# A change to a kernel

A Trainium2 kernel in raw Bass. Each change is traced through the code before it is run; then its result is given, and at the end why.

## The inputs

From the reference program:

~~~python
D_MODEL = 1024
BATCH = 1
SEQ = 256
DEPTH = 1
DEC_BATCH = 8
DEC_SEQ = 1
PAST_LEN = 2048
PAGE_SIZE = 128
C_CONF = D_MODEL
CONF_GROUPS = 16
K_CONF = 31
D_INNER = D_MODEL
SSM_HEAD_DIM = 64
N_SSM_HEADS = D_INNER // SSM_HEAD_DIM
N_SSM_GROUPS = 4
D_STATE = 128
K_SSM = 4
CHUNK = 128
CONV_DIM = D_INNER + 2 * N_SSM_GROUPS * D_STATE
D_MIX = C_CONF + D_INNER
IN_COLS = 2 * C_CONF + D_INNER + CONV_DIM + N_SSM_HEADS
N_EXPERT_GROUPS = 4
EXPERTS_PER_GROUP = 4
N_EXPERTS = N_EXPERT_GROUPS * EXPERTS_PER_GROUP
TOP_K = 2
D_FF_EXPERT = D_MODEL // 2
PLE_DIM = 256
EPS = 1e-6
kernel_name = 'hybrid_conv_ssd_hmoe_step'
~~~

The reference program's inputs, by name, type and shape:

~~~text
x_prompt: float32 [1, 256, 1024]
x_sample: float32 [8, 1, 1024]
p_prompt: float32 [1, 1, 256, 256]
p_sample: float32 [1, 8, 1, 256]
state_conf_conv: float32 [1, 8, 30, 1024]
state_ssm_conv: float32 [1, 8, 3, 2048]
state_ssm: float32 [1, 8, 16, 64, 128]
g_mix: float32 [1, 1024]
w_in: float32 [1, 1024, 5136]
conf_dw_w: float32 [1, 31, 1024]
conf_dw_b: float32 [1, 1024]
conf_ln_g: float32 [1, 1024]
conf_ln_b: float32 [1, 1024]
ssm_conv_w: float32 [1, 4, 2048]
ssm_conv_b: float32 [1, 2048]
dt_bias: float32 [1, 16]
a_log: float32 [1, 16]
d_skip: float32 [1, 16]
ssm_norm_g: float32 [1, 1024]
w_out: float32 [1, 2048, 1024]
g_ffn: float32 [1, 1024]
w_rg: float32 [1, 1024, 4]
b_rg: float32 [1, 4]
w_re: float32 [1, 1024, 16]
b_re: float32 [1, 16]
w_gate_e: float32 [1, 16, 1024, 512]
w_up_e: float32 [1, 16, 1024, 512]
w_down_e: float32 [1, 16, 512, 1024]
g_ple: float32 [1, 1024]
w_ple_gate: float32 [1, 1024, 1024]
w_ple: float32 [1, 256, 1024]
g_final: float32 [1024]
~~~

## The kernel

This version passes the check below. Parts that the changes do not touch are left out, as marked.

~~~python
from contextlib import ExitStack
import math
import numpy as np
import concourse.bass as bass
from concourse import mybir
ALU = mybir.AluOpType
ACT = mybir.ActivationFunctionType
AX = mybir.AxisListType
F32 = mybir.dt.float32
I32 = mybir.dt.int32
P = 128
D = 1024
KD = D // P
NPR = 256
NSM = 8
T = NPR + NSM
KC = 31
# ... lines 18 to 21 left out
NX = 16
# ... lines 23 to 32 left out
MOER = 12
AHEAD = 4
NWIN = 20
NWOUT = 8
PLE_FIRST = 6
MOE_SLOT = [8, 4, 5, 6, 7, 9, 10, 11, 3, 0, 1, 2]
W_IN_ORDER = [(c[0], int(c[1])) for c in "g0 x0 x1 g1 x2 x3 g2 g3 x4 x5 g4 g5 x6 x7 g6 g7 z0 z1 z2 z3".split()]
PE_CONV = [4, 5, 6, 7]
SEQ = [(kind, i, q) for kind, i in W_IN_ORDER[:16] for q in range(2)]
SEQ += [("c", 4, 0), ("c", 5, 0), ("z", 0, 0), ("z", 0, 1), ("c", 6, 0), ("z", 1, 0), ("c", 7, 0), ("z", 1, 1)]
SEQ += [("z", i, q) for i in (2, 3) for q in range(2)]
POS = {item: n for n, item in enumerate(SEQ)}
NFIRST = 32
NSEQ = len(SEQ)
# ... lines 47 to 53 stand in the diff
PRM = {}
_at = 0
for _n, _w in (("g_mix", 8), ("conv_b", 8), ("ln_g", 8), ("ln_b", 8), ("ssm_g", 8), ("g_ffn", 8), ("g_ple", 8),
               ("g_final", 8), ("d_skip", 8), ("xconv_b", 16), ("conv_w", 8 * KC), ("xconv_w", 16 * KS)):
    PRM[_n] = (_at, _w)
    _at += _w
NPRM = _at
def build(nc, xT, pT, w_in, w_dt, w_out, w_moe, w_router, b_router, w_pleg, w_ple, params, hparams,
          conf_s, ssm_s, state_s, yT, conf_p_out, ssm_p_out, h_p_out, conf_s_out, ssm_s_out, h_s_out):
    with ExitStack() as ctx:
        def sb(name, shape, dt=F32):
            return ctx.enter_context(nc.sbuf_tensor(name, shape, dt))
        def sem(name):
            return ctx.enter_context(nc.semaphore(name))
# ... lines 68 to 71 left out
        ident = sb("ident", [P, P])
# ... lines 73 to 78 left out
        glu = sb("glu", [P, KD, KC - 1 + NPR])
        cat = sb("cat", [P, 2 * KD, T])
        xraw = sb("xraw", [P, NX, KS - 1 + NPR])
        xraw_s = sb("xraw_s", [P, NX, KS, NSM])
        xbc = sb("xbc", [P, NX, T])
# ... lines 84 to 101 left out
        glu_s = scratch[:, 10240:12224].rearrange("p (j k b) -> p j k b", j=KD, k=KC)
# ... lines 103 to 107 left out
        bc_keep = prod[0:64, 0:P]
        bc_cols = prod[:, P:P + 64]
        bbc = glu[:, :, :].rearrange("p a b -> p (a b)")[:, 0:2048].rearrange("p (q b n) -> p q b n", q=2, b=NSM)
# ... lines 111 to 124 left out
        c0 = glu[:, :, :].rearrange("p a b -> p (a b)")
# ... lines 126 to 128 left out
        before = c0[:, 896:1024]
# ... lines 130 to 145 left out
        base, ps_both, q_both, gs_both = [small(807 + 6 * i, 2, 3) for i in range(4)]
        gs1, gs2 = [small(825 + 3 * i, 3, 1) for i in range(2)]
        over = small(831, 2, 3, MAXQ - 1)
        mc = r0[:, 871:872]
        nr = r0[:, 872:873]
        iota4 = r0[:, 873:877]
        iota16 = r0[:, 877:893]
        limits = r0[:, 893:893 + MAXQ - 1]
        rs_tok = r0[:, 900:903]
        wr = c0[:, 1152:1408].rearrange("p (k n) -> p k n", k=KD)
        br = c0[:, 1408:1428]
        logit_f = c0[:, 1432:1432 + T]
        raw = c0[:, 1696:1696 + T]
        tokid = c0[:, 1960:1963]
# ... lines 160 to 166 stand in the diff
        pt = btok[:, :, :, :].rearrange("p c g n -> p (c g n)")[:, 0:2 * T].rearrange("p (k n) -> p k n", k=2)
        w_ple_k = [hst[:, :], cbm[:, :, :, :].rearrange("p c g n -> p (c g n)")]
        pw = cat[:, 8:16, :]
        sg = a0[:, 0:4 * T].rearrange("p (q n) -> p q n", q=4)
        rs_gate = a0[:, 4 * T:5 * T]
# ... lines 172 to 179 stand in the diff
        tile = lambda x: x.rearrange("p (k n) -> p k n", k=4)
        ahead = [tile(flat(cat[:, 0:8, :])[:, 0:SLOT]), tile(flat(u[:, :, :])[:, 0:SLOT]), tile(a0[:, D:D + SLOT]), None]
        ahead_parts = [w_k.rearrange("p (k n) -> p k n", k=2) for w_k in w_ple_k]
        def par(name, i=0, n=None):
            a, w = PRM[name]
            return prm[:, a + i:a + i + (1 if n is None else n)]
        in_x = [sem(f"in_x{i}") for i in range(2)]
        in_small, in_conv, in_wr, in_p = [sem("in_" + n) for n in
            ("params", "conv_states", "router", "ple")]
        in_st = [sem(f"in_state{i}") for i in range(STATES)]
        consts = sem("consts")
        mix_loaded = [sem(f"mix_loaded{i}") for i in range(MIXR)]
        sq_ready = sem("sq_ready")
        stat_ready = sem("stat_ready")
# ... lines 194 to 197 left out
        glu_ready = sem("glu_ready")
# ... lines 199 to 204 left out
        xconv_done = sem("xconv_done")
        xbc_ready = sem("xbc_ready")
# ... lines 207 to 214 left out
        htok_ready = sem("htok_ready")
        xtok_psum = sem("xtok_psum")
        xtok_ready = sem("xtok_ready")
        btok_psum = sem("btok_psum")
        btok_ready = sem("btok_ready")
        cb_psum = sem("cb_psum")
        cb_ready = sem("cb_ready")
        bc_psum = sem("bc_psum")
# ... lines 223 to 231 left out
        rows_kept = sem("rows_kept")
# ... lines 233 to 267 left out
        moe_loaded = [sem(f"moe_loaded{i}") for i in range(MOER)]
        y_done = [sem(f"y_done{o}") for o in range(2)]
        ahead_loaded = sem("ahead_loaded")
        moe_used = [sem(f"moe_used{i}") for i in range(MOER - 1)] + [y_done[1]]
        gate_done, up_done = moe_used[3], moe_used[7]
        silu_ready = sem("silu_ready")
        hid_ready = sem("hid_ready")
        hidt_psum = sem("hidt_psum")
        hidt_ready = sem("hidt_ready")
        selt_psum = sem("selt_psum")
        selt_ready = sem("selt_ready")
        ytok_ready = [sem(f"ytok_ready{o}") for o in range(2)]
        sc_psum = sem("sc_psum")
        sc_added = sem("sc_added")
# ... lines 282 to 288 stand in the diff
        pw_ready = sem("pw_ready")
        ple_loaded = [sem(f"ple_loaded{i}") for i in range(4)]
        gate_psum = sem("gate_psum")
        gate_scaled = sem("gate_scaled")
        gate_sig = sem("gate_sig")
        h_ple = sem("h_ple")
        yo_ready = sem("yo_ready")
        sq_sum = sem("sq_sum")
        gained = sem("gained")
        block = ctx.enter_context(nc.Block())
        @block.sync
        def _(sp):
            def read(n):
                if n < NWIN:
                    sp.wait_ge(proj_ready, SLOT_DONE[n])
                elif n < NWIN + NWOUT // 2:
                    sp.wait_ge(out_used, n - NWIN + 1)
                else:
                    sp.wait_ge(o_psum, 2 * (n - NWIN - NWOUT // 2) + 2)
            for i in range(2):
                sp.dma_start(h[:, 4 * i:4 * i + 4, :], xT[:, 4 * i:4 * i + 4, :]).then_inc(in_x[i], 16)
            def spread_taps():
                for g in range(4):
                    n = min(8, KC - 8 * g)
                    for i in range(4):
# ... lines 314 to 332 stand in the diff
                s = MOE_SLOT[j]
                if s < MIXR:
                    read(last_user[s])
                elif s == 3:
                    sp.wait_ge(proj_ready, POS["c", 7, 0] + 1)
                elif s >= 9:
                    sp.wait_ge(ycat_ready, NG)
                    sp.wait_ge(out_conf, 32)
                    sp.wait_ge(y_s_ready, KD)
                elif s == 8:
                    sp.wait_ge(y_s_ready, KD)
                else:
                    sp.wait_ge(out_h_s, 16 * KD)
                    sp.wait_ge(y_s_ready, KD)
                    sp.wait_ge(proj_ready, POS["c", 7, 0] + 1)
                sp.dma_start(ring[:, s, :], w_moe[0, j]).then_inc(moe_loaded[j], 16)
            for n in range(NWIN + NWOUT):
                if n == MIXR:
                    sp.wait_ge(consts, 1)
                    spread_taps()
                if n >= MIXR:
# ... lines 354 to 360 stand in the diff
            for j in range(9, MOER):
                load_first(j)
            def load_ahead(j):
                sp.dma_start(ahead[j], w_moe[1, j].rearrange("p (k n) -> p k n", k=4)).then_inc(ahead_loaded, 16)
            sp.wait_ge(o_psum, KD)
            load_ahead(0)
            sp.wait_ge(utok_ready, 2)
            sp.dma_start(u_rows[0:NPR, :].rearrange("(t p) n -> p t n", t=2), utok[:, 0:2, :]).then_inc(u_stored, 16)
            sp.wait_ge(utok_ready, 3)
            sp.dma_start(u_rows[NPR:T, :], utok[0:NSM, 2, :]).then_inc(u_stored, 16)
            sp.wait_ge(utok_psum, 3)
            load_ahead(1)
            sp.wait_ge(u_stored, 32)
# ... lines 374 to 406 left out
        def _(pool):
            g = nc.gpsimd
            g.memset(ident[:, :], 0.0)
# ... lines 410 to 415 left out
            g.memset(glu[:, :, 0:KC - 1], 0.0)
            g.memset(xraw[:, :, 0:KS - 1], 0.0).then_inc(pool_self, 1)
            pool.wait_ge(pool_self, 1)
            g.affine_select(out=ident[:, :], in_=ident[:, :], compare_op=ALU.not_equal, fill=1.0, base=0,
# ... lines 420 to 423 left out
            g.tensor_tensor(fold[:, :], ident[:, 0:32], ident[:, 32:64], ALU.add)
            g.tensor_tensor(taps[:, 0, 0, 0, :], ident[:, 64:96], ident[:, 96:128], ALU.add).then_inc(pool_self, 1)
# ... lines 426 to 428 left out
            pool.dma_start(glu_s[:, :, 0:KC - 1, :], conf_s).then_inc(in_conv, 16)
# ... lines 430 to 442 left out
            def make_taps(q):
                pool.wait_ge(taps_loaded, 16 * 16)
                if q >= 2:
                    pool.wait_ge(proj_ready, POS["c", PE_CONV[q - 2], 0] + 1)
                w = tap_w[:, q].rearrange("p i r -> p (i r)")
                g.tensor_tensor(taps[:, q % 2].rearrange("p i r m -> p (i r) m"),
                                w.unsqueeze(2).to_broadcast([P, 32, 32]), fold[:, :].unsqueeze(1).to_broadcast([P, 32, 32]),
                                ALU.mult).then_inc(taps_ready, 1)
            pool.wait_ge(in_conv, 32)
            for j in range(KD):
                if j == 2:
                    pool.wait_ge(hrow_ready, 1)
                    pool.dma_start(acs_rows[:, :], hs[:, 3, 0:NPR]).then_inc(rows_stored, 16)
                pool.wait_ge(proj_evac, POS["g", j, 1] + 1)
                g.tensor_tensor(glu[:, j, KC - 1:], asg[:, 0, j % 2, 0:NPR], asg[:, 1, j % 2, 0:NPR], ALU.mult)
                g.tensor_tensor(glu_s[:, j, KC - 1, :], asg[:, 0, j % 2, NPR:T], asg[:, 1, j % 2, NPR:T],
                                ALU.mult).then_inc(glu_ready, 1)
                if 3 <= j < 5:
                    make_taps(j - 3)
                if j == 6:
# ... lines 463 to 470 stand in the diff
            def spread_b(gr):
                pool.dma_start(bbc[:, gr % 2], bc_rows[gr].unsqueeze(0).to_broadcast([P, NSM, P])).then_inc(b_loaded[gr % 2], 16)
# ... lines 473 to 489 stand in the diff
                    spread_b(i // 2 + 2)
                if i in (3, 5):
                    pool.wait_ge(y_s_ready, i - 1)
                    spread_c(i // 2 + 1)
            pool.wait_ge(st_ready, 2 * NG)
            pool.dma_start(h_p_out, hst[:, :]).then_inc(out_h_p, 16)
            pool.wait_ge(ln_n, 4)
            pool.wait_ge(out_conf, 32)
            g.memset(wr[:, :, 20:32], 0.0)
            pool.dma_start(wr[:, :, 0:20], w_router).then_inc(in_wr, 16)
            pool.wait_ge(in_wr, 16)
            g.tensor_tensor(wr[:, :, 0:20], wr[:, :, 0:20], par("g_ffn", 0, KD).unsqueeze(2).to_broadcast([P, KD, 20]),
                            ALU.mult)\
# ... lines 503 to 533 left out
        def _(act):
# ... lines 535 to 571 left out
            def evacuate(n):
                kind, i, q = SEQ[n]
                bank = BANK[n]
                if kind == "g" and i >= 2:
                    act.wait_ge(glu_ready, i - 1)
                act.wait_ge(proj_ready, n + 1)
                if kind == "g":
                    ins = a.activation(asg[:, q, i % 2, :], ps[:, bank, 0:T], ACT.Sigmoid if q else ACT.Copy)
                elif kind == "x":
                    a.activation(xraw[:, 2 * i + q, KS - 1:], ps[:, bank, 0:NPR], ACT.Copy)
                    ins = a.activation(xraw_s[:, 2 * i + q, KS - 1, :], ps[:, bank, NPR:T], ACT.Copy)
                elif kind == "c":
                    ins = a.activation(cat[:, i, 0:NPR], ps[:, bank, 0:NPR], ACT.Identity, bias=par("conv_b", i))
                else:
                    ins = a.activation(zs[:, 2 * i + q, :], ps[:, bank, 0:T], ACT.Copy if n < Z_SILU else ACT.Silu)
                ins.then_inc(proj_evac, 1)
            act.wait_ge(pool_self, 1)
            for s in range(16):
                evacuate(2 * s)
                evacuate(2 * s + 1)
# ... lines 592 to 612 left out
            def decode(i):
# ... lines 614 to 616 left out
                for b in range(NSM):
                    at = state[:, i % STATES, b, :]
                    a.activation(at, at, ACT.Copy, scale=chd[:, i, 8 + b:9 + b])
                act.wait_ge(b_loaded[i // 2 % 2], 16 * (i // 4 + 1))
                if i == 2:
                    act.wait_ge(conv_s_done, 1)
                if i >= 3:
                    act.wait_ge(snew_ready, i - 2)
                for b in range(NSM):
                    ins = a.activation(outer[i % 3][:, b, :], bbc[:, i // 2 % 2, b, :], ACT.Copy, scale=dtx[:, i, b:b + 1])
                ins.then_inc(outer_ready, 1)
            for m in range(0, NX, 2):
                act.wait_ge(xconv_done, m // 2 + 1)
                a.activation(xbc[:, m:m + 2, 0:NPR], xbc[:, m:m + 2, 0:NPR], ACT.Silu).then_inc(xbc_ready, 1)
            act.wait_ge(xconv_done, NX // 2 + 1)
            act.wait_ge(conv_done, KD - len(PE_CONV))
            a.activation(xbc[:, 0:KD, NPR:T], xbc[:, 0:KD, NPR:T], ACT.Silu)
            a.activation(bc_cols.rearrange("p (m b) -> p m b", m=8), xbc[:, KD:NX, NPR:T], ACT.Silu).then_inc(xbc_ready, 1)
            act.wait_ge(rows_stored, 16)
# ... lines 636 to 652 stand in the diff
                    if i + 1 >= NG:
                        exp_carry(i + 1)
                    if i + 3 < 2 * NG:
                        spread(i + 3)
                if i == 6:
                    act.wait_ge(proj_evac, Z_SILU)
                    z0 = zs[:, 0:6, :]
                    a.activation(z0, z0, ACT.Silu)
                decode(i)
                for n in AFTER_ITEM[i]:
                    evacuate(n)
            load_table(ACT.Ln)
            for gr in range(NG):
                act.wait_ge(ycat_ready, gr + 1)
# ... lines 667 to 678 left out
            a.activation(glu[:, :, 0:T], cat[:, 0:8, :], ACT.Square).then_inc(ln_sq, 1)
# ... lines 680 to 688 left out
            for c in range(KD):
                act.wait_ge(o_added, c + 1)
                square(2, c, sq2)
                a.activation(u[:, c, :], h[:, c, :], ACT.Copy, scale=par("g_ffn", c)).then_inc(u_ready, 1)
            root(2, rs_ffn)
            act.wait_ge(logt_psum, 2)
            a.activation(rs_tok[:, 0:2], ps[:, 0, 300:302], ACT.Copy)
            link(a.activation(rs_tok[0:NSM, 2:3], ps[0:NSM, 0, 302:303], ACT.Copy))
            def keep_rows(t):
                tn = TOK[t][1]
                act.wait_ge(utok_psum, t + 1)
                a.activation(utok[0:tn, t, :].rearrange("p (b n) -> p b n", b=2), ps[0:tn, 2 + 2 * t:4 + 2 * t, :],
                             ACT.Copy, scale=rs_tok[0:tn, t:t + 1]).then_inc(utok_ready, 1)
# ... lines 702 to 706 left out
            for j in range(KD):
# ... lines 708 to 710 left out
                if j == PLE_FIRST:
                    act.wait_ge(xg_psum, 1)
                    a.activation(xg.rearrange("p (b c) n -> p b (c n)", b=2), ps[:, 5:7, :], ACT.Copy).then_inc(xg_ready, 1)
                act.wait_ge(pw_psum, j + 1)
                a.activation(pw[:, j, :], ps[:, 3 + j % 2, 0:T], ACT.Copy).then_inc(pw_ready, 1)
# ... lines 716 to 719 left out
            with act.Fori(1, end) as step:
# ... lines 721 to 723 left out
                a.activation(hidt, ps[:, 2, :].rearrange("p (k n) -> p k n", k=4), ACT.Copy).then_inc(hidt_ready, 1)
                for o in range(2):
                    act.wait_ge(y_done[o], step)
                    a.activation(ysb[:, 4 * o:4 * o + 4].rearrange("p c n -> p (c n)"), ps[:, 3 + o, :], ACT.Copy)\
                        .then_inc(ytok_ready[o], 1)
                act.wait_ge(xg_psum, step + 1)
                a.activation(xg.rearrange("p (b c) n -> p b (c n)", b=2), ps[:, 5:7, :], ACT.Copy).then_inc(xg_ready, 1)
            load_table(ACT.Ln)
            for c in range(KD):
                act.wait_ge(sc_added, added + c + 1)
                a.activation(u[:, c, :], h[:, c, :], ACT.Copy, scale=par("g_ple", c)).then_inc(u_ready, 1)
            root(3, rs_gate)
            load_table(ACT.Sigmoid)
            for j in range(KD):
# ... lines 738 to 741 left out
                if j:
                    act.wait_ge(h_ple, j)
                    square(4, j - 1, cat)
                    a.activation(yo[:, j - 1, :], h[:, j - 1, :], ACT.Copy, scale=par("g_final", j - 1))\
# ... lines 746 to 748 left out
            a.activation(yo[:, KD - 1, :], h[:, KD - 1, :], ACT.Copy, scale=par("g_final", KD - 1)).then_inc(gained, 1)
            root(4)
        @block.tensor
        def _(pe):
            mm = nc.tensor.matmul
            tr = nc.tensor.transpose
# ... lines 755 to 781 left out
            def project(n):
                kind, i, q = SEQ[n]
                if BEFORE[n] >= 0:
                    pe.wait_ge(proj_evac, BEFORE[n] + 1)
                if kind == "c":
                    x = PE_CONV.index(i)
                    pe.wait_ge(taps_ready, x + 1)
                    pe.wait_ge(x4_loaded[x % 2], 4 * 16 * (x // 2 + 1))
                    for r in range(8):
                        for b in range(4):
                            ins = mm(ps[32 * b:32 * b + 32, BANK[n], 0:NPR], taps[:, x % 2, b, r, :],
                                     x4[:, x % 2, b, r:r + NPR], start=(r == 0), stop=(r == 7))
                    ins.then_inc(proj_ready, 1)
                    return
                s = W_IN_ORDER.index((kind, i))
                if q == 0:
                    pe.wait_ge(mix_loaded[s % MIXR], 16 * (s // MIXR + 1))
                wv = ring[:, s % MIXR, :].rearrange("p (k n) -> p k n", k=KD)
                for k in range(KD):
                    ins = mm(ps[:, BANK[n], 0:T], wv[:, k, q * P:(q + 1) * P], u[:, k, :],
                             start=(k == 0), stop=(k == KD - 1))
                ins.then_inc(proj_ready, 1)
            def item(i):
# ... lines 805 to 811 stand in the diff
                else:
                    pe.wait_ge(cb_ready, i + 1)
                for r in range(4):
                    hd = 4 * gr + r
                    q = (r % 2) * HD
                    o = ps[q:q + HD, bank, (r // 2) * P:(r // 2 + 1) * P]
                    mm(o, xdt[:, c, hd * HD:(hd + 1) * HD], mexp[:, i % 2, r, :], start=True, stop=(c == 0))
                    if c == 1:
                        mm(o, hst[:, hd * HD:(hd + 1) * HD], ea[:, r, :], start=False, stop=True)
                mm(ps[:, bank, 256:512], btok[:, c, gr, :], xdec[:, c, gr * 256:(gr + 1) * 256],
                   start=True, stop=True).then_inc(y_psum, 1)
            for n in range(NFIRST):
                project(n)
            pe.wait_ge(hrow_ready, 2)
            for v, row in enumerate((2, 1, 0)):
                for c in range(2):
                    ins = tr(ps[:, 7, (2 * v + c) * NH:(2 * v + c + 1) * NH], hs[:, row, c * Q:(c + 1) * Q],
                             ident[0:NH, 0:NH])
            for hd in range(NH):
                j, q = hd // 2, HD * (hd % 2)
                ins = mm(ps[q:q + HD, 7, P + 16 * j:P + 16 * j + 16], ident[0:NH, hd:hd + 1].to_broadcast([NH, HD]),
# ... lines 833 to 868 stand in the diff
                    project(n)
            pe.wait_ge(conv_done, KD - len(PE_CONV))
            pe.wait_ge(proj_evac, NSEQ)
            pe.wait_ge(conv_s_done, 1)
            pe.wait_ge(ea_ready, NG)
            pe.wait_ge(dif_ready, 2 * NG)
            mean_of(cat, 7, mean_k).then_inc(ln_stat, 1)
            pe.wait_ge(rows_kept, 1)
            pe.wait_ge(y_ready, 2 * NG)
            pe.wait_ge(st_ready, 2 * NG)
            for gr in range(NG):
                pe.wait_ge(gsq_ready, gr + 1)
                mean_of(u, 3 + gr, mean_g, n0=2 * gr, n=2).then_inc(gstat, 1)
            def w_out_half(n, hf):
                s = NWIN + 4 * hf + n // 2
                pe.wait_ge(mix_loaded[s % MIXR], 16 * (s // MIXR + 1))
                wv = ring[:, s % MIXR, :].rearrange("p (k n) -> p k n", k=KD)
                for k in range(KD):
                    if n == 0:
                        pe.wait_ge(a_out_ready if hf else m_out_ready, k + 1)
                    ins = mm(ps[:, n, 0:T], wv[:, k, (n % 2) * P:(n % 2 + 1) * P], cat[:, 8 * (1 - hf) + k, :],
                             start=(hf == 0 and k == 0), stop=(hf == 1 and k == KD - 1))
                    if k == KD - 1 and n % 2 and hf == 0:
                        ins.then_inc(out_used, 1)
                return ins
            for n in range(KD):
# ... lines 895 to 897 left out
                if n == 2:
                    pe.wait_ge(ln_sq, 1)
                    mean_of(glu, 7, mean_k).then_inc(ln_stat, 1)
# ... lines 901 to 912 left out
            def turn_tokens(t):
                t0, tn = TOK[t]
                for j in range(KD):
                    pe.wait_ge(u_ready, KD + j + 1)
                    ins = tr(ps[0:tn, 2 + 2 * t + j // 4, (j % 4) * P:(j % 4 + 1) * P], u[:, j, t0:t0 + tn], ident[:, :])
# ... lines 918 to 924 left out
            for t, (t0, tn) in enumerate(TOK):
                ins = mm(ps[0:tn, 0, 300 + t:301 + t], rs_ffn[:, t0:t0 + tn], ident[:, 0:1], start=True, stop=True)
# ... lines 927 to 955 left out
            def turn_rows():
                for c in range(KD):
                    ins = tr(ps[:, 5 + c // 4, (c % 4) * P:(c % 4 + 1) * P], xgt[:, c * P:(c + 1) * P], ident[:, :])
# ... lines 959 to 985 left out
            def expert_step(step, landed, gate_tiles, behind):
# ... lines 987 to 990 left out
                for gu in range(2):
# ... lines 992 to 996 left out
                    for hf in range(2):
                        for k in range(4):
                            for e in range(2):
                                j = 4 * gu + 2 * hf + e
# ... lines 1001 to 1006 left out
                                ins = mm(ps[e * CAP:(e + 1) * CAP, gu, :], xg[:, 4 * hf + k, e * CAP:(e + 1) * CAP],
                                         wk, start=(hf == 0 and k == 0), stop=(hf == 1 and k == 3))
# ... lines 1009 to 1014 left out
                for k in range(4):
                    ins = tr(ps[:, 2, k * P:(k + 1) * P], hid[:, k * P:(k + 1) * P], ident[:, :])
# ... lines 1017 to 1022 left out
                for hf in range(2):
                    for k in range(2):
                        for o in range(2):
                            for e in range(2):
                                j = 8 + 2 * hf + e
# ... lines 1028 to 1030 left out
                                ins = mm(ps[e * CAP:(e + 1) * CAP, 3 + o, :], hidt[:, 2 * hf + k, e * CAP:(e + 1) * CAP],
                                         wv[:, k, o * 512:(o + 1) * 512], start=(hf == 0 and k == 0),
                                         stop=(hf == 1 and k == 1))
                                if k == 1 and o == 1:
                                    ins.then_inc(moe_used[j], 1)
                                elif k == 1 and hf == 1 and e == 1:
                                    ins.then_inc(y_done[0], 1)
                pe.wait_ge(selw_ready, step)
                for t, (t0, tn) in enumerate(TOK):
                    ins = tr(ps[:, 2, t0:t0 + tn], selw[0:tn, t, :], ident[0:tn, 0:tn])
# ... lines 1041 to 1067 left out
        def _(dve):
# ... lines 1069 to 1112 left out
            def decode_conv_x():
                dve.wait_ge(in_conv, 32)
                pr = cbm[:, 0, 0:2, :].rearrange("p a (m k b) -> p (a m) k b", m=4, k=KS)
                xw = par("xconv_w", 0, NX * KS).rearrange("p (m k) -> p m k", m=NX)
# ... lines 1117 to 1120 left out
                v.tensor_tensor(xbc[:, :, NPR:T], xbc[:, :, NPR:T],
                                par("xconv_b", 0, NX).unsqueeze(2).to_broadcast([P, NX, NSM]), ALU.add)\
                    .then_inc(xconv_done, 1)
            cw = par("conv_w", 0, KD * KC)
            def decode_conv():
                dve.wait_ge(glu_ready, KD)
                prod_s = scratch[:, 6200:6200 + KD * KC * NSM]
                link(v.tensor_tensor(prod_s.rearrange("p (a b) -> p a b", b=NSM),
                                     glu_s.rearrange("p j k b -> p (j k) b"),
                                     cw.unsqueeze(2).to_broadcast([P, KD * KC, NSM]), ALU.mult))
                link(v.tensor_reduce(cat[:, 0:KD, NPR:T], prod_s.rearrange("p (j k b) -> p j b k", j=KD, k=KC), AX.X,
# ... lines 1132 to 1135 left out
            def conv_x(m):
                dve.wait_ge(proj_evac, POS["x", m // 2, 1] + 1)
                if m:
                    dve.wait_ge(xconv_done, m // 2)
# ... lines 1140 to 1152 left out
                ins.then_inc(xconv_done, 1)
            at_tap = [0, 0]
            def conv(j, k0, k1):
                if k0 == 0:
                    dve.wait_ge(glu_ready, j + 1)
                    if j:
                        dve.wait_ge(conv_done, j)
                for k in range(k0, k1):
                    src, w, q = glu[:, j, k:k + NPR], par("conv_w", j * KC + k), k % 2
# ... lines 1162 to 1169 left out
                if k1 == KC:
                    dve.wait_ge(dve_self, at_tap[0])
                    v.tensor_tensor(cat[:, j, 0:NPR], cat[:, j, 0:NPR], prod[:, :], ALU.add).then_inc(conv_done, 1)
            for q, j in enumerate(range(4)):
                if j == 3:
                    dve.wait_ge(dt_act, 5)
                    v.tensor_tensor(hs[:, E, 0:NPR], hs[:, DT, 0:NPR], hs[:, DEC, 0:NPR], ALU.mult).then_inc(hrow_ready, 1)
                conv(j, 0, KC)
                conv_x(4 * q)
                conv_x(4 * q + 2)
            decode_conv_x()
            decode_conv()
            dve.wait_ge(htok_psum, 1)
            v.tensor_copy(chd[:, :, :], ps[:, 7, P:2 * P].rearrange("p (j n) -> p j n", j=KD))
            v.tensor_copy(htok[:, :, :], ps[:, 7, 0:6 * NH].rearrange("p (v n) -> p v n", v=6)).then_inc(htok_ready, 1)
# ... lines 1185 to 1191 stand in the diff
                for dst, row in ((xdt, c), (xdec, 2 + c)):
# ... lines 1193 to 1198 stand in the diff
                                causal.unsqueeze(1).to_broadcast([P, NG, P]), ALU.mult).then_inc(cb_ready, 1)
            dve.wait_ge(cb_ready, 2)
            def spread_done(i):
                c, gr = divmod(i, NG)
                dve.wait_ge(exp_ready, i + 1)
                v.tensor_tensor(mexp[:, i % 2, :, :], mexp[:, i % 2, :, :],
                                cbm[:, c, gr, :].unsqueeze(1).to_broadcast([P, 4, P]), ALU.mult).then_inc(m_ready, 1)
                if c == 1:
                    dve.wait_ge(ea_ready, gr + 1)
                    link(v.tensor_copy(cdec[:, :], ea[:, :, P - 1]))
                    v.tensor_tensor(ea[:, :, :], ea[:, :, :],
                                    xbc[:, 12 + gr, Q:2 * Q].unsqueeze(1).to_broadcast([P, 4, P]), ALU.mult)\
                        .then_inc(ce_ready, 1)
# ... lines 1212 to 1245 left out
                    at[b % 2] = mark(v.tensor_tensor_reduce(
                        out=pr_s[:, 256 + P * (b % 2):256 + P * (b % 2 + 1)], in0=state[:, i % STATES, b, :],
                        in1=cbc[:, i // 2 % 2, b, :], scale=1.0, scalar=0.0, op0=ALU.mult, op1=ALU.add,
                        accum_out=cat[:, 8 + i, NPR + b:NPR + b + 1]))
                dve.wait_ge(dve_self, at[1])
                v.scalar_tensor_tensor(out=cat[:, 8 + i, NPR:T], in0=xbc[:, i, NPR:T], scalar=par("d_skip", i),
                                       in1=cat[:, 8 + i, NPR:T], op0=ALU.mult, op1=ALU.add).then_inc(y_s_ready, 1)
            dve.wait_ge(xbc_ready, NX // 2 + 1)
            v.tensor_tensor(dtx[:, :, :], xbc[:, 0:KD, NPR:T], chd[:, :, 0:8], ALU.mult).then_inc(dtx_ready, 1)
            difference(0)
            for i in range(2 * NG):
                if i == NG:
                    dve.wait_ge(st_ready, NG)
                if i + 1 < 2 * NG:
# ... lines 1260 to 1265 stand in the diff
                    decode(i - 2)
            def gate_y(gr):
                dve.wait_ge(y_s_ready, 2 * gr + 2)
                v.tensor_tensor(cat[:, 8 + 2 * gr:10 + 2 * gr, :], cat[:, 8 + 2 * gr:10 + 2 * gr, :],
                                zs[:, 2 * gr:2 * gr + 2, :], ALU.mult).then_inc(ycat_ready, 1)
            dve.wait_ge(proj_evac, NSEQ)
            dve.wait_ge(y_ready, 2 * NG)
            for gr in range(3):
                gate_y(gr)
            decode(6)
            decode(7)
            gate_y(3)
            dve.wait_ge(ln_stat, 1)
            v.tensor_tensor(cat[:, 0:8, :], cat[:, 0:8, :],
# ... lines 1280 to 1453 left out
def _layout(x):
# ... lines 1455 to 1474 left out
    ar = {
        "xT": feat(rows(x["x_prompt"], x["x_sample"]), KD),
        "pT": feat(rows(x["p_prompt"], x["p_sample"]), 2),
        "w_in": slots(np.concatenate([by_kind[kind][:, i] for kind, i in W_IN_ORDER], axis=1), KD, 256),
# ... lines 1479 to 1488 left out
        "ssm_s": feat(f(x["state_ssm_conv"])[0].transpose(1, 0, 2), NX),
# ... lines 1490 to 1492 left out
_OUTS = [("yT", (P, KD, T)), ("conf_p_out", (P, KD, KC - 1)), ("ssm_p_out", (P, NX, KS - 1)), ("h_p_out", (P, D)),
         ("conf_s_out", (P, KD, KC - 1, NSM)), ("ssm_s_out", (P, NX, KS - 1, NSM)), ("h_s_out", (P, KD, NSM, P))]
def kernel(**inputs):
# ... lines 1496 to 1499 left out
    for name, a in _layout(inputs).items():
        arrays[f"in_{name}"] = a
        args[name] = nc.dram_tensor(f"in_{name}", a.shape, F32, kind="ExternalInput").ap()
    for name, shape in _OUTS:
        args[name] = nc.dram_tensor(f"out_{name}", shape, F32, kind="ExternalOutput").ap()
# ... lines 1505 to 1508 left out
    return (
        y[:NPR].reshape(1, NPR, D),
        y[NPR:].reshape(NSM, 1, D),
        o["conf_p_out"].transpose(2, 1, 0).reshape(1, 1, KC - 1, D),
        o["ssm_p_out"].transpose(2, 1, 0).reshape(1, 1, KS - 1, NX * P),
        o["h_p_out"].reshape(P, NH, HD).transpose(1, 2, 0).reshape(1, 1, NH, HD, P),
        o["conf_s_out"].transpose(3, 2, 1, 0).reshape(1, NSM, KC - 1, D),
        o["ssm_s_out"].transpose(3, 2, 1, 0).reshape(1, NSM, KS - 1, NX * P),
        o["h_s_out"].transpose(2, 1, 0, 3).reshape(1, NSM, NH, HD, P),
    )
~~~

## The check

Each version is built for the chip and then run in the instruction-level simulator with its race detector on. The run must end, and the outputs must be finite and agree with the reference within bounds. A version can fail by a data race, a semaphore race, a deadlock, NaN or inf, wrong values, a read of memory that it has not written, or a refusal by the build. The simulator fills memory that was never written with NaN and refuses most reads of bytes that still belong to an earlier tile.

## Change 1, to the kernel above

~~~diff
--- before.py
+++ after.py
@@ -47,7 +47,7 @@
 BANK = [n % 4 if n < NFIRST - 4 else n % 2 for n in range(NSEQ)]
 BEFORE = [max((m for m in range(n) if BANK[m] == BANK[n]), default=-1) for n in range(NSEQ)]
 SLOT_DONE = [POS[kind, i, 1] + 1 for kind, i in W_IN_ORDER]
-AFTER_ITEM = [range(36 + i, 37 + i) for i in range(8)]
+AFTER_ITEM = [range(34, 36), range(36, 38)] + [range(36 + i, 37 + i) for i in range(2, 8)]
 Z_SILU = POS["z", 3, 0]
 NORM_BANK = [None, 4, 0, 4, 5]
 TOK = [(0, 128), (128, 128), (256, 8)]
@@ -160,7 +160,7 @@
         rs_ffn = c0[:, 1968:1968 + T]
         nsteps = sb("nsteps", [P, 3], I32)
         slot_tok = sb("slot_tok", [P, 1], I32)
-        glu_rows = nc.dram_tensor("glu_rows", [2, P, KC - 1 + NPR], F32, kind="Internal").ap()
+        glu_rows = nc.dram_tensor("glu_rows", [4, P, KC - 1 + NPR], F32, kind="Internal").ap()
         acs_rows = nc.dram_tensor("acs_rows", [NH, NPR], F32, kind="Internal").ap()
         bc_rows = nc.dram_tensor("bc_rows", [8, NSM, P], F32, kind="Internal").ap()
         u_rows = nc.dram_tensor("u_rows", [T, D], F32, kind="Internal").ap()
@@ -172,8 +172,8 @@
         yo = ring[:, 0:2, :].rearrange("p a b -> p (a b)")[:, 0:KD * T].rearrange("p (j n) -> p j n", j=KD)
         sq2 = x0[:, 0:KD * T].rearrange("p (j n) -> p j n", j=KD)
         ps = ctx.enter_context(nc.psum_tensor("ps", [P, 8, 512], F32))
-        XT = [2, 3, 5, 6]
-        BC = [4, 7]
+        XT = [5, 6, 2, 3]
+        BC = [7, 4]
         SC = [3, 4, 7, 0]
         SC_LAST = [5, 6, 7, 2]
         flat = lambda x: x.rearrange("p a b -> p (a b)")
@@ -282,7 +282,7 @@
         sel_steps = sem("sel_steps")
         taps_loaded = sem("taps_loaded")
         taps_ready = sem("taps_ready")
-        glu_stored = sem("glu_stored")
+        glu_stored = [sem(f"glu_stored{q}") for q in range(len(PE_CONV))]
         x4_loaded = [sem(f"x4_loaded{q}") for q in range(2)]
         g_root = sem("g_root")
         pw_psum = sem("pw_psum")
@@ -314,19 +314,20 @@
                         w = params[32 * i:32 * i + 32, PRM["conv_w"][0]:PRM["conv_w"][0] + KD * KC]
                         w = w.rearrange("p (j k) -> p j k", j=KD)[:, PE_CONV[0]:, 8 * g:8 * g + n]
                         sp.dma_start(tap_w[32 * g:32 * g + 32, :, i, 0:n], w).then_inc(taps_loaded, 16)
+            def store_glu(j):
+                sp.wait_ge(glu_ready, j + 1)
+                sp.dma_start(glu_rows[PE_CONV.index(j)], glu[:, j, :]).then_inc(glu_stored[PE_CONV.index(j)], 16)
             def spread_glu(j):
                 q = PE_CONV.index(j)
-                sp.wait_ge(glu_ready, j + 1)
+                sp.wait_ge(glu_stored[q], 16)
                 if q >= 2:
                     sp.wait_ge(proj_ready, POS["c", PE_CONV[q - 2], 0] + 1)
                 else:
                     sp.wait_ge(consts, 1)
-                sp.dma_start(glu_rows[q % 2], glu[:, j, :]).then_inc(glu_stored, 16)
-                sp.wait_ge(glu_stored, 16 * (q + 1))
                 for g in range(4):
                     n = min(NPR + 7, KC - 1 + NPR - 8 * g)
                     sp.dma_start(x4[32 * g:32 * g + 32, q % 2, :, 0:n],
-                                 glu_rows[q % 2, :, 8 * g:8 * g + n].rearrange("(i p) t -> p i t", i=4))\
+                                 glu_rows[q, :, 8 * g:8 * g + n].rearrange("(i p) t -> p i t", i=4))\
                         .then_inc(x4_loaded[q % 2], 16)
             last_user = {n % MIXR: n for n in range(NWIN + NWOUT)}
             def load_first(j):
@@ -354,7 +355,9 @@
                     read(n - MIXR)
                 src = w_in[n] if n < NWIN else w_out[n - NWIN]
                 sp.dma_start(ring[:, n % MIXR, :], src).then_inc(mix_loaded[n % MIXR], 16)
-                for j in {14: (4,), 15: (5,), 17: (6,), 18: (7,)}.get(n, ()):
+                for j in {13: (4,), 14: (5,), 17: (6,), 18: (7,)}.get(n, ()):
+                    store_glu(j)
+                for j in {14: (4,), 15: (5,), 18: (6, 7)}.get(n, ()):
                     spread_glu(j)
                 for j in {22: (0, 1, 2, 3), 23: (4, 5), 24: (6, 7), 25: (8,)}.get(n, ()):
                     load_first(j)
@@ -463,8 +466,6 @@
                     pool.wait_ge(proj_evac, POS["x", 7, 1] + 1)
                     pool.dma_start(ssm_p_out, xraw[:, :, NPR:]).then_inc(out_ssm_p, 16)
                     pool.dma_start(ssm_s_out, xraw_s[:, :, 1:, :]).then_inc(out_ssm_s, 16)
-            make_taps(2)
-            make_taps(3)
             pool.wait_ge(glu_ready, KD)
             pool.dma_start(conf_p_out, glu[:, :, NPR:]).then_inc(out_conf, 16)
             pool.dma_start(conf_s_out, glu_s[:, :, 1:, :]).then_inc(out_conf, 16)
@@ -473,17 +474,19 @@
             def spread_c(gr):
                 pool.dma_start(cbc[:, gr % 2], bc_rows[NG + gr].unsqueeze(0).to_broadcast([P, NSM, P]))\
                     .then_inc(c_loaded[gr % 2], 16)
+            make_taps(2)
             pool.wait_ge(rows_kept, 1)
             pool.wait_ge(rows_stored, 16)
             pool.dma_start(bc_rows.rearrange("m b n -> (m b) n"), bc_keep).then_inc(rows_stored, 16)
             pool.wait_ge(rows_stored, 32)
             pool.wait_ge(out_conf, 32)
             pool.wait_ge(conv_done, KD - len(PE_CONV))
-            for q in range(2):
-                pool.wait_ge(x4_loaded[q], 4 * 16 * 2)
+            for q in range(len(PE_CONV)):
+                pool.wait_ge(glu_stored[q], 16)
             for gr in range(2):
                 spread_b(gr)
                 spread_c(gr)
+            make_taps(3)
             for i in range(KD):
                 new_states(i)
                 if i in (1, 3):
@@ -636,17 +639,16 @@
             act.wait_ge(glu_ready, KD)
             spread(0)
             spread(1)
-            for n in range(NFIRST, 36):
-                evacuate(n)
-                if n == NFIRST + 1:
-                    act.wait_ge(bc_psum, 1)
-                    a.activation(bc_keep, ps[0:64, 7, 0:P], ACT.Copy).then_inc(rows_kept, 1)
+            evacuate(NFIRST)
+            act.wait_ge(bc_psum, 1)
+            a.activation(bc_keep, ps[0:64, 4, 0:P], ACT.Copy).then_inc(rows_kept, 1)
             for c in range(2):
                 act.wait_ge(btok_psum, c + 1)
                 a.activation(btok[:, c, :, :], ps[:, BC[c], :].rearrange("p (g n) -> p g n", g=NG), ACT.Copy)\
                     .then_inc(btok_ready, 1)
             exp_of(0)
             spread(2)
+            evacuate(NFIRST + 1)
             for i in range(2 * NG):
                 if i + 1 < 2 * NG:
                     exp_of(i + 1)
@@ -805,7 +807,11 @@
                 c, gr = divmod(i, NG)
                 bank = 5 + i % 2
                 pe.wait_ge(m_ready, i + 1)
-                if c == 1:
+                if c == 0:
+                    pe.wait_ge(btok_ready, 1)
+                else:
+                    pe.wait_ge(btok_ready, 2)
+                    pe.wait_ge(xtok_ready, 4)
                     pe.wait_ge(ce_ready, gr + 1)
                 if i >= 2:
                     pe.wait_ge(y_ready, i - 1)
@@ -833,36 +839,31 @@
                          hs[:, 2:6:2, NPR:T], start=True, stop=True)
             ins.then_inc(htok_psum, 1)
             project(NFIRST)
-            project(NFIRST + 1)
+            pe.wait_ge(xbc_ready, NX // 2 + 1)
+            tr(ps[0:64, 4, 0:P], bc_cols, ident[:, :]).then_inc(bc_psum, 1)
             pe.wait_ge(proj_evac, NFIRST - 2)
+            pe.wait_ge(xconv_done, NX // 2)
             for c in range(2):
-                if c == 1:
-                    pe.wait_ge(xconv_done, NX // 2)
                 for hf in range(2):
                     for j in range(4):
-                        if c == 0:
-                            pe.wait_ge(xbc_ready, (4 * hf + j) // 2 + 1)
                         ins = tr(ps[:, XT[2 * c + hf], j * P:(j + 1) * P], xbc[:, 4 * hf + j, c * Q:(c + 1) * Q],
                                  ident[:, :])
                     ins.then_inc(xtok_psum, 1)
-            pe.wait_ge(xbc_ready, NX // 2 + 1)
-            pe.wait_ge(htok_ready, 1)
-            tr(ps[0:64, 7, 0:P], bc_cols, ident[:, :]).then_inc(bc_psum, 1)
-            project(NFIRST + 2)
-            project(NFIRST + 3)
-            pe.wait_ge(xbc_ready, NX // 2)
             for c in range(2):
-                if c == 1:
+                if c == 0:
+                    pe.wait_ge(htok_ready, 1)
+                else:
                     pe.wait_ge(rows_kept, 1)
                 for gr in range(NG):
                     ins = tr(ps[:, BC[c], gr * P:(gr + 1) * P], xbc[:, 8 + gr, c * Q:(c + 1) * Q], ident[:, :])
                 ins.then_inc(btok_psum, 1)
             for c in range(2):
-                pe.wait_ge(xtok_ready, 3 + c)
+                pe.wait_ge(xtok_ready, 1 + c)
                 for gr in range(NG):
                     ins = mm(ps[:, 5 + c, gr * P:(gr + 1) * P], xbc[:, 8 + gr, c * Q:(c + 1) * Q],
                              xbc[:, 12 + gr, c * Q:(c + 1) * Q], start=True, stop=True)
                 ins.then_inc(cb_psum, 1)
+            project(NFIRST + 1)
             for i in range(2 * NG):
                 item(i)
                 for n in AFTER_ITEM[i]:
@@ -1185,7 +1186,7 @@
             dve.wait_ge(htok_ready, 1)
             dve.wait_ge(out_ssm_p, 16)
             dve.wait_ge(xconv_done, NX // 2 + 1)
-            for i in range(4):
+            def scale_x(i):
                 c, hf = divmod(i, 2)
                 dve.wait_ge(xtok_psum, i + 1)
                 src = ps[:, XT[i], :].rearrange("p (h d) -> p h d", h=8)
@@ -1193,6 +1194,8 @@
                     ins = v.tensor_tensor(dst[:, c, hf * 512:(hf + 1) * 512].rearrange("p (h d) -> p h d", h=8), src,
                                           htok[:, row, hf * 8:hf * 8 + 8].unsqueeze(2).to_broadcast([P, 8, HD]), ALU.mult)
                 ins.then_inc(xtok_ready, 1)
+            scale_x(0)
+            scale_x(1)
             for c in range(2):
                 dve.wait_ge(cb_psum, c + 1)
                 v.tensor_tensor(cbm[:, c, :, :], ps[:, 5 + c, :].rearrange("p (g n) -> p g n", g=NG),
@@ -1260,6 +1263,8 @@
                     difference(i + 1)
                 spread_done(i)
                 take(i)
+                if i < 2:
+                    scale_x(2 + i)
                 if i == 1:
                     dve.wait_ge(out_ssm_s, 16)
                 if i >= 2:
~~~

### Trace

1. The diff, hunk by hunk.
- `AFTER_ITEM`: items 34-35 follow item 0, 36-37 follow item 1, 38..43 follow items 2..7.
- `glu_rows` grows to four DRAM rows.
- `XT` becomes [5, 6, 2, 3] and `BC` becomes [7, 4].
- `glu_stored` becomes four semaphores.
- SP: `store_glu` is split from `spread_glu`. Stores go at n=13, 14, 17, 18 and spreads at n=14, 15, 18 (6 and 7).
- Pool: `make_taps(2)` moves after the `out_conf` DMAs, `make_taps(3)` after the first spreads. The `x4_loaded` waits become `glu_stored` waits.
- ACT: `bc_keep` reads bank 4, evacuate(33) moves after `spread(2)`.
- PE `item`: new `btok_ready` and `xtok_ready` waits.
- PE: the `bc_cols` transpose moves early into bank 4, project(33) moves after the cb matmuls, and `xtok_ready` thresholds become 1 + c.
- DVE: `scale_x(2)`, `scale_x(3)` move into the item loop.

2. Positions. SEQ: 32=c4, 33=c5, 34-35=z0, 36=c6, 37=z1q0, 38=c7, 39=z1q1, 40-43=z2, z3. `BANK` is n % 2 from n=28. In `W_IN_ORDER`, g4=10, g5=11, x6=12, x7=13, g6=14, g7=15, z0..z3=16..19. MIXR is left out. `taps` and `x4` are released by `s == 3` and the `else` branch of `load_first`, and `MOE_SLOT` uses `s < MIXR` for slots 0-2, so MIXR=3 fits the printed lines.

3. Does SP form a cycle with PE through the slots? With MIXR=3, n=13 waits on `read(10)`, then `glu_ready` 5, which needs only the g4 evacuation. At n=17, `read(14)` needs proj_ready 30, then `store_glu(6)`. At n=18, `read(15)` needs 32, `store_glu(7)` follows, `spread_glu(6)` waits proj_ready 33 (c4) and `spread_glu(7)` waits 34 (c5). project(33) needs `taps_ready` 2 (Pool j=4) and `x4_loaded[1]` 64 (n=15), neither behind n=18. n=19 waits `read(16)` = proj_ready 36, after item 0. z1 (slot n=17) and z2 (n=18) are issued before those waits. No cycle on SP.

4. Does Pool form a cycle? `make_taps(2)` waits proj_ready 33; project(32) needs `taps_ready` 1 and `x4_loaded[0]` 64, both early. `rows_kept` follows evacuate(32) and `bc_psum`. `make_taps(3)` waits proj_ready 34. project(33) stands behind the cb matmuls, which need `xtok_ready` 1, 2 from DVE and `rows_kept` from ACT, with no Pool work later than `make_taps(3)`. project(36) needs `taps_ready` 3 and project(38) needs 4; both can be met. Pool runs through.

5. ACT and DVE against the item loop. evacuate(33) waits proj_ready 34, which PE gives before item(0). `exp_of(0)` precedes it, and `m_ready` 1 follows from it. `scale_x(2)` runs after `take(0)` and needs `xtok_psum` 3, already given. item(4) waits `xtok_ready` 4, given after `take(1)`. ACT `decode(0)` waits `b_loaded[0]`, issued before `make_taps(3)`. The bodies of `spread`, `exp_of`, `take`, `difference` and `new_states` are left out.

6. Semaphore counts. Each `glu_stored[q]` gets one DMA and is waited at 16. `x4_loaded[0]` takes 64 at n=14 and 64 more only after proj_ready 33, so PE's wait for 64 has passed first; `x4_loaded[1]` likewise behind proj_ready 34. Each count has one meaning.

7. `bbc` overlays `glu` and is overwritten by `spread_b`. Its readers are the four stores (closed by the `glu_stored[q]` waits), `conf_p_out` (`out_conf` 32) and DVE `conv` (`conv_done` 4). `glu_rows[q]` is written before its read through `sp.wait_ge(glu_stored[q], 16)`. Closed.

8. The per-pair waits `pe.wait_ge(xbc_ready, (4 * hf + j) // 2 + 1)` and `xbc_ready` 8 are gone. `pe.wait_ge(xbc_ready, NX // 2 + 1)` = 9 now stands before all these transposes. It covers the eight Silu pairs and the `bc_cols` write, whose activation carries the ninth increment.

9. Bank 4. The transpose of `bc_cols` writes `ps[0:64, 4, 0:P]`. In the old code the first `BC[0]` = 4 transpose wrote the bank later. The earlier reader is the norm with `NORM_BANK[1]` = 4, whose lines are left out; every g, x and z projection reads `u`, which the printed lines suggest follows that norm. ACT reads after `bc_psum`, and `BC[1]` = 4 is overwritten after `pe.wait_ge(rows_kept, 1)`. The later `mean_of(u, 3 + gr)` into bank 4 follows item(4), which waited `btok_ready` 2. Ordered.

10. Bank 7. DVE reads `chd` and `htok` from it, with `htok_ready` on the second copy. `BC[0]` transposes wait `htok_ready` 1. The old code leaned on that same increment for its bank 7 write over columns 0:P only, and its `BC[1]` = 7 write over all 512 columns came later, behind `rows_kept`. The new write over `chd`'s source columns P:2P rests on `htok_ready` alone, which fires on the DVE instruction after the `chd` copy. The Trainium skill, "PSUM — Partial Sum Buffer", calls the VectorE queue strict FIFO; the old path to those columns also ran through that increment and `xtok`-free waits, so the dependency is no weaker. ACT reads bank 7 after `btok_psum` 1, and `mean_of(cat, 7)` follows item(0)'s `btok_ready` 1.

11. Banks 5, 6, 2, 3. Banks 2 and 3 were last projected at n=26, 27, covered by `proj_evac` 30. `scale_x(0)` reads bank 5; cb c=0 writes bank 5 after `xtok_ready` 1, and bank 6 after 2. item(0), item(1) wait `cb_ready` 1, 2. Banks 2, 3 stay unread until `take(0)`, `take(1)`, and no projection from 28 on touches them. Bank 3 is rewritten by `mean_of` after item(4)'s `xtok_ready` 4. Each bank has its guard.

12. Reads that lost the old `xtok_ready` 3, 4. item(0..3) read `xdt[:, 0]`, `xdec[:, 0]`, covered by the cb waits 1 and 2. c=1 items wait 4. `btok[:, c]` is now waited explicitly.

13. Do the late writes `xdt[:, 1]`, `xdec[:, 1]` alias something newly live? They now land after `dtx`, `difference(0..2)` and `take(0..1)`. They were previously written before those and read after them, so those ops cannot share the bytes. The waits `out_ssm_p` 16 and `xconv_done` 9 still precede them. `xdt` and `xdec` definitions are left out.

14. `bc_keep` and `bc_cols` sit in `prod`, which `conv` uses; ACT's `conv_done` 4 wait precedes both writes. evacuate(33) writes `cat[:, 5, 0:NPR]` into a region PE next reads only after `proj_evac` NSEQ. project(34) waits `proj_evac` 33, and project(35) waits 34, given by the moved evacuate(33). `Z_SILU` = 42 is waited at ACT i=6, when evacuations through 41 have been issued after i=5, giving 42. The count holds.

15. No cycle, shared count or unguarded bank appears in the printed lines. The riskiest new access is the cb matmul overwriting banks 5 and 6 while `scale_x` holds them, closed by `pe.wait_ge(xtok_ready, 1 + c)`; next is the early bank 4 transpose, closed on the read side by `rows_kept`. Remaining doubt lies in the omitted `spread` and `take` bodies. The version should pass.

Verdict before the run: it passes the check (chance of passing: 77 in 100).

### Result

The version passed the check.

## Why change 1 passed

A near version failed with a semaphore race:

~~~text
SemaphoreRace: SP (I-103) waits for semaphore $236 glu_stored >= 16, which can be met by SP (I-97) (incremented it to 16) and also by SP (I-101) (incremented it to 32): on hardware the wait may pass after either.
~~~

From that version to this one (the hunks that bear on the fault; 12 others are left out):

~~~diff
--- before.py
+++ after.py
@@ -283,5 +283,5 @@
         taps_loaded = sem("taps_loaded")
         taps_ready = sem("taps_ready")
-        glu_stored = sem("glu_stored")
+        glu_stored = [sem(f"glu_stored{q}") for q in range(len(PE_CONV))]
         x4_loaded = [sem(f"x4_loaded{q}") for q in range(2)]
         g_root = sem("g_root")
@@ -317,8 +317,8 @@
             def store_glu(j):
                 sp.wait_ge(glu_ready, j + 1)
-                sp.dma_start(glu_rows[PE_CONV.index(j)], glu[:, j, :]).then_inc(glu_stored, 16)
+                sp.dma_start(glu_rows[PE_CONV.index(j)], glu[:, j, :]).then_inc(glu_stored[PE_CONV.index(j)], 16)
             def spread_glu(j):
                 q = PE_CONV.index(j)
-                sp.wait_ge(glu_stored, 16 * (q + 1))
+                sp.wait_ge(glu_stored[q], 16)
                 if q >= 2:
                     sp.wait_ge(proj_ready, POS["c", PE_CONV[q - 2], 0] + 1)
@@ -483,8 +482,10 @@
             pool.wait_ge(out_conf, 32)
             pool.wait_ge(conv_done, KD - len(PE_CONV))
-            pool.wait_ge(glu_stored, 16 * len(PE_CONV))
+            for q in range(len(PE_CONV)):
+                pool.wait_ge(glu_stored[q], 16)
             for gr in range(2):
                 spread_b(gr)
                 spread_c(gr)
+            make_taps(3)
             for i in range(KD):
                 new_states(i)
~~~

The weakest place was the split of `store_glu` from `spread_glu`. At n=14 SP issues `store_glu(5)` before `spread_glu(4)` waits, so two stores to `glu_rows` can be in flight together; at n=18 the same holds for j=6 and j=7. The version holds because each store increments its own semaphore, `then_inc(glu_stored[PE_CONV.index(j)], 16)`, and each spread waits `sp.wait_ge(glu_stored[q], 16)`. One DMA alone fills that count.

The near version kept one `glu_stored` and waited `16 * (q + 1)`. Its message names a wait for 16 that I-97 or I-101 can meet, two SP DMAs that take the count to 16 and to 32. In the printed lines only `store_glu` increments the semaphore, and the only SP wait for 16 is q=0, the one in `spread_glu(4)`.

The rule comes from the Trainium skill, "DMA: Bandwidth & Descriptors": when two DMAs in flight share a semaphore, early completions of the later one can fill the count before the earlier one has landed, and completion is not FIFO per issuing engine. The message agrees. On a chip `x4` could load a stale `glu_rows` row (not run).

The original kernel also used one semaphore, protected there because `sp.wait_ge(glu_stored, 16 * (q + 1))` directly followed each store, leaving one store in flight. The pass settles the simulator's check, not the chip.

The trace in hindsight. The forecast was right. Step 6 decided it: one DMA per `glu_stored[q]`, waited at 16. It did not note that the stores at n=13 and n=14 overlap.

Step 11 is loosely worded, not false, in "Banks 2, 3 stay unread until `take(0)`, `take(1)`": the printed readers are `scale_x(2)` and `scale_x(3)`, issued after those calls. Its guard, `xtok_ready` 4, is correct. Step 3 is false in saying that `glu_ready` 5 "needs only the g4 evacuation": Pool reaches j=4 only after `pool.wait_ge(in_conv, 32)`, `pool.wait_ge(hrow_ready, 1)` at j=2 and the `taps_loaded` wait in `make_taps(0)` at j=3. Step 13 overstates the delay: `scale_x(2)` is issued before `difference(2)` and `take(1)`, and only `scale_x(3)` follows them. Neither error changed the verdict.

Steps 2 and 3 rested on an inferred MIXR=3, step 9 on omitted norm lines, steps 5 and 13 on omitted bodies and the `xdt`, `xdec` definitions. The pass settles those doubts, and step 10's reliance on `htok_ready`, for the simulator only.

To carry over. When a DMA is moved ahead of the wait for an earlier DMA, list which DMAs on that semaphore can be in flight at each wait; a partial count is safe only if each increment that the wait does not count is ordered after the wait or after the increments that it counts, and a semaphore of its own for each in-flight DMA avoids the question.
